# A change to a kernel

A Trainium2 kernel in raw Bass. Each change is traced through the code before it is run; then its result is given, and at the end why.

## The inputs

From the reference program:

~~~python
D_MODEL = 1024
BATCH = 1
SEQ = 256
DEPTH = 1
N_MEM = 256
D_MIX = D_MODEL
N_HEADS_A = 8
N_KV_A = 2
HEAD_DIM_A = 64
GQA_GROUP = N_HEADS_A // N_KV_A
WINDOW = 128
BLOCK = 128
NUM_BUCKETS = 32
MAX_EXACT = NUM_BUCKETS // 2
MAX_DISTANCE = 128
N_HEADS_B = 4
HEAD_DIM_B = 128
CHUNK = 128
CONV_WIDTH = 4
N_HEADS_X = 4
HEAD_DIM_X = D_MODEL // N_HEADS_X
N_GROUPS = 4
EXPERTS_PER_GROUP = 8
N_EXPERTS = N_GROUPS * EXPERTS_PER_GROUP
TOP_K = 2
D_EXPERT = 512
EPS = 1e-6
NEG_INF = -1e30
W_A_Q = N_HEADS_A * HEAD_DIM_A
W_A_KV = N_KV_A * HEAD_DIM_A
W_B = N_HEADS_B * HEAD_DIM_B
IN_WIDTHS = (W_A_Q, W_A_KV, W_A_KV, W_B, W_B, W_B, W_B, N_HEADS_B, N_HEADS_B)
D_IN = sum(IN_WIDTHS)
IN_SPLITS = tuple(int(c) for c in np.cumsum(IN_WIDTHS)[:-1])
kernel_name = 'hymba_swa_mlstm_hmoe_layer'
~~~

The reference program's inputs, by name, type and shape:

~~~text
x: float32 [1, 256, 1024]
mem: float32 [1, 256, 1024]
rel_bias_table: float32 [32, 8]
norm_mix: float32 [1, 1024]
w_in: float32 [1, 1024, 2824]
attn_sinks: float32 [1, 8]
conv_w: float32 [1, 4, 1, 1024]
conv_b: float32 [1, 1024]
gate_bias_i: float32 [1, 4]
gate_bias_f: float32 [1, 4]
mlstm_norm: float32 [1, 512]
w_out: float32 [1, 1024, 1024]
norm_cross: float32 [1, 1024]
norm_mem: float32 [1, 1024]
w_cq: float32 [1, 1024, 1024]
w_ck: float32 [1, 1024, 1024]
w_cv: float32 [1, 1024, 1024]
w_co: float32 [1, 1024, 1024]
norm_moe: float32 [1, 1024]
w_router_group: float32 [1, 1024, 4]
b_router_group: float32 [1, 4]
w_router_expert: float32 [1, 1024, 32]
b_router_expert: float32 [1, 32]
w_exp_gate: float32 [1, 32, 1024, 512]
w_exp_up: float32 [1, 32, 1024, 512]
w_exp_down: float32 [1, 32, 512, 1024]
norm_final: float32 [1024]
~~~

## The kernel

This version passes the check below. Parts that the changes do not touch are left out, as marked.

~~~python
from contextlib import ExitStack
import concourse.bass as bass
from concourse import mybir
F32 = mybir.dt.float32
I32 = mybir.dt.int32
ALU = mybir.AluOpType
ACT = mybir.ActivationFunctionType
AX_X = mybir.AxisListType.X
P = 128
T = 256
NT = T // P
D = 1024
KD = D // P
# ... lines 14 to 24 left out
RING = 6
# ... lines 26 to 28 left out
K_ID, K_TRIU, K_STRICT, K_MTS, K_MST, K_ONES, K_SLOT, K_RG, K_RE = (
    0, 128, 256, 384, 512, 640, 768, 896, 900)
K_ALL = 932
R_MIX, R_CROSS, R_MEM, R_MOE, R_MLSTM, R_CW, R_CB, R_ALL = 0, 8, 16, 24, 32, 36, 68, 76
B_ALL = 8 + 8 + 36
ORDER_OF_JOBS = """
    dve rows xT0a xT0b xT1a xT1b gates    act U0    dve bcum    act U1 bias    dve R0 R1
# ... lines 36 to 44 stand in the diff
        if word in ("dve", "act"):
# ... lines 46 to 56 stand in the diff
        out[name] = (bank, seen.get(bank, 0), last.get(bank))
        seen[bank] = seen.get(bank, 0) + 1
        freed[bank, by] = freed.get((bank, by), 0) + 1
        last[bank] = (by, freed[bank, by])
    return out, last
class Lane:
    def __init__(self, eng, chain):
        self.eng, self.chain, self.count, self.last = eng, chain, {}, None
    def did(self, ins, sem=None):
        sem = self.chain if sem is None else sem
        self.count[sem.name] = self.count.get(sem.name, 0) + 1
        ins.then_inc(sem, 1)
        self.last = (sem, self.count[sem.name])
    def settle(self):
        self.eng.wait_ge(*self.last)
def hymba_layer(nc, x, mem, rel_bias_table, w_in, w_out, w_cq, w_ck, w_cv, w_co, w_exp_gate, w_exp_up,
                w_exp_down, norm_final, vectors, biases, routers, const_tile, const_bands, out):
    jobs, last_of_bank = job_table()
    with ExitStack() as ctx:
        def sb(name, shape, dt=F32):
            return ctx.enter_context(nc.sbuf_tensor(name, shape, dt))
        def sem(name):
            return ctx.enter_context(nc.semaphore(name))
        ring = [sb(f"ring{i}", [P, 8, 512]) for i in range(RING)]
# ... lines 81 to 89 left out
        hT = take(2048).rearrange("p (k t) -> p k t", k=KD)
# ... lines 91 to 93 left out
        hmT = hvo_f[:, 0:2048].rearrange("p (k t) -> p k t", k=KD)
# ... lines 95 to 107 left out
        wg8 = take(64).rearrange("p (k c) -> p k c", k=KD)
        wr = take(8 * 36).rearrange("p (k c) -> p k c", k=KD)
        cst = take(K_ALL)
        vecs = take(R_ALL)
# ... lines 112 to 137 left out
        gbias, sinks, rbias = small[:, 0:8], small[:, 8:16], small[:, 16:52]
# ... lines 139 to 146 left out
        def c3(ap, a):
            return ap.rearrange("p (a b) -> p a b", a=a)
        ident = cst[:, K_ID:K_ID + 128]
        ones = cst[:, K_ONES:K_ONES + 128]
        def over(ap, n):
            return ap.unsqueeze(2).to_broadcast([ap.shape[0], ap.shape[1], n])
        def again(ap, m):
            return ap.unsqueeze(1).to_broadcast([ap.shape[0], m, ap.shape[1]])
        bank = [ctx.enter_context(nc.psum_tensor(f"bank{i}", [P, 512], F32)) for i in range(8)]
        skew = nc.dram_tensor("skew_dram", [HA, P, 384], F32, kind="Internal").ap()
        s_x = [sem(f"s_x{t}") for t in range(NT)]
        s_mem, s_rows, s_cst, s_small = sem("s_mem"), sem("s_rows"), sem("s_cst"), sem("s_small")
# ... lines 159 to 165 stand in the diff
        c_dve, c_act, c_pool, c_pe = sem("c_dve"), sem("c_act"), sem("c_pool"), sem("c_pe")
        s_mean, s_root = sem("s_mean"), sem("s_root")
# ... lines 168 to 179 left out
        s_sig, s_hb = sem("s_sig"), sem("s_hb")
        s_z, s_pe_a, s_pn = sem("s_z"), sem("s_pe_a"), sem("s_pn")
# ... lines 182 to 188 stand in the diff
            eng.wait_ge(s_filled[b], before + 1)
            return bank[b]
        def freed(name, by):
            assert (name, jobs[name][0], by) in JOBS
            return s_freed[jobs[name][0], by]
# ... lines 194 to 199 left out
        N_PL = len(places)
        HVO = 6
        gain_f = hvo_f[:, 0:1024]
        hT_f = hT.rearrange("p k t -> p (k t)")
        xe, gu = hT_f[:, 0:1024].rearrange("p (k s) -> p k s", k=KD), [hT_f[:, 1024:1536], hT_f[:, 1536:2048]]
# ... lines 205 to 217 left out
        lg, gx, gq, ohg, el, eq, oh1, oh2, sel, posr = (
            r3(36), r3(4), r3(4), r3(4), r3(32), r3(32), r3(32), r3(32), r3(32), r3(32))
        gmax, gsum, mr, e1, e2, rr, g1, g2 = (r3(1) for _ in range(8))
# ... lines 221 to 225 left out
        s_we = [[sem(f"s_we{i}_{h}") for h in range(2)] for i in range(N_PL)]
# ... lines 227 to 251 left out
        def load_half(sp, e, which, place, half):
# ... lines 253 to 255 left out
            dst = places[place % N_PL][:, 4 * half:4 * half + 4, :].rearrange("p a b -> p (a b)").rearrange("p (k n) -> p k n", k=k // 2)
            sp.dma_start(dst, src).then_inc(s_we[place % N_PL][half], 16)
        def reached(eng, sem_, n):
            if not isinstance(n, int) or n > 0:
                eng.wait_ge(sem_, n)
        ORDER = ((0, 0), (0, 1), (1, 0), (1, 1), (0, 2), (1, 2))
        LAP = N_PL // 2
        def moe_sync(sp):
            def load(pair, j, n, halves=(0, 1)):
# ... lines 265 to 277 stand in the diff
                    for half in range(2):
                        for jj in (j, j + 1):
                            if half == 0:
                                sem_, count = ((s_gu, 2 * G - 2), (s_down, G - 1), (s_gu, 2 * G - 1))[j // 2]
                                reached(sp, sem_, count)
# ... lines 283 to 285 left out
            with sp.Fori(1, 3) as r:
                for i in range(LAP):
                    one_pair(LAP * r + i + 1, LAP * r + i + 1, i)
            sp.wait_ge(s_cnt, 1)
            with sp.If(sp.value_load(cmaxi[0:1, 0:1], min_val=0, max_val=T) > SLOTS):
                with sp.Fori(1, BLOCKS) as blk:
                    sp.wait_ge(s_down, PAIRS * blk)
                    for j in range(6):
                        load(0, j, j)
                    with sp.Fori(0, 3) as r:
                        for i in range(LAP):
                            one_pair(PAIRS * blk + LAP * r + i + 1, LAP * r + i + 1, i)
                sp.wait_ge(s_down, PAIRS * BLOCKS - 1)
            sp.wait_ge(s_down, PAIRS - 1)
            sp.dma_start(gain_f, norm_final.partition_broadcast(P)).then_inc(s_gain, 16)
            for t in range(NT):
                for half in range(2):
                    cols = slice(half * 512, (half + 1) * 512)
# ... lines 304 to 311 stand in the diff
            did(nc.scalar.activation(rr, rr, ACT.Exp), s_route_e)
            def one_pair(G, blk, r=None, i=None, first=False):
                for e in range(2):
                    n = 2 * G + e + 1
                    act.wait_ge(s_gu, n)
                    act.wait_ge(s_t, n)
                    nc.scalar.copy(gu[e], bank[6][:, :]).then_inc(s_gue, 1)
                    act.wait_ge(s_t, n + 2)
                    g_t = bank[7][:, :].rearrange("p (f s) -> p f s", f=4)[:, :, 0:64]
                    nc.scalar.activation(E_f[e].rearrange("p (f s) -> p f s", f=4), g_t, ACT.Exp, scale=-1.0).then_inc(s_ee, 1)
                reached(act, s_down, G + 1)
                reached(act, s_comb, G)
                nc.scalar.copy(O[:, 0:512], bank[4][:, :])
                nc.scalar.copy(O[:, 512:1024], bank[5][:, :]).then_inc(s_o, 1)
            all_pairs(act, one_pair)
            nc.scalar.copy(mark[:, 0:1], ones[:, 0:1]).then_inc(s_all_o, 1)
            for t in range(NT):
                for half in range(2):
                    act.wait_ge(s_sum, 2 * t + half + 1)
                    cols = slice(half * 512, (half + 1) * 512)
                    did(nc.scalar.activation(xn[:, t, cols], x_sb[:, t, cols], ACT.Square, scale=D ** -0.5,
                                             accum_out=oms[:, 2 * t + half:2 * t + half + 1]), s_sq)
        def moe_pe(pe, open_job, close_job, transposes):
            pe.wait_ge(s_zero, 1)
            def clear_y(t):
                for i in (2 * t, 2 * t + 1):
# ... lines 338 to 358 stand in the diff
            nc.tensor.matmul(b[:, 0:32], strict, sel[:, 0, :], start=True, stop=True)
            nc.tensor.matmul(b[:, 32:64], ones, sel[:, 0, :], start=True, stop=False)
# ... lines 361 to 369 stand in the diff
                n = j if r is None else 6 * (i + 1) + j
                before = (10 if n % N_PL < 6 else 9) * blk
                lap = 0 if r is None else 3 * r
                pe.wait_ge(s_we[n % N_PL][half], 16 * (before + lap + n // N_PL + 1))
                return places[n % N_PL]
            def gather(G):
                reached(pe, s_pg, G + 1)
                for k in range(KD):
                    for t in range(NT):
                        mm = nc.tensor.matmul(bank[4 + k // 4][:, (k % 4) * P:(k % 4 + 1) * P], xn[:, t, k * P:(k + 1) * P],
                                              Pg[:, t, :], start=(t == 0), stop=(t == NT - 1))
                mm.then_inc(s_gat, 1)
            def gate_up(blk, r, i, e):
                for k in range(KD):
                    if k % 4 == 0:
                        w = [expert_half(blk, r, i, 2 * e + m, k // 4) for m in range(2)]
                    for half in range(2):
                        mm = nc.tensor.matmul(bank[6][64 * half:64 * half + 64, :], xe[:, k, 64 * e:64 * e + 64], w[half][:, k, :],
                                              start=(k == 0), stop=(k == KD - 1))
                mm.then_inc(s_gu, 1)
            def turn(G, e):
                reached(pe, s_gue, 2 * G + e + 1)
                reached(pe, s_h, 2 * G + e)
                for f in range(4):
                    mm = nc.tensor.transpose(bank[7][:, f * P:(f + 1) * P], gu[e][:, f * P:(f + 1) * P], ident)
                mm.then_inc(s_t, 1)
            def combine(t, half):
                return nc.tensor.matmul(bank[2 * t + half][:, :], ST[:, t * P:(t + 1) * P], O[:, half * 512:(half + 1) * 512],
# ... lines 398 to 400 left out
            def one_pair(G, blk, r=None, i=None, first=False):
# ... lines 402 to 406 left out
                turn(G, 0)
                gate_up(blk, r, i, 1)
                turn(G, 1)
                reached(pe, s_sg, G + 1)
                for t in range(NT):
                    mm = nc.tensor.transpose(bank[6][:, t * P:(t + 1) * P], Sg[:, t, :], ident)
# ... lines 413 to 422 left out
                for f in range(4):
                    if f % 2 == 0:
                        w = [expert_half(blk, r, i, 4 + e, f // 2)[:, :, :].rearrange("p a b -> p (a b)") for e in range(2)]
                    for half in range(2):
                        for e in range(2):
                            lo = f * 1024 + half * 512
                            mm = nc.tensor.matmul(bank[4 + half][64 * e:64 * e + 64, :], hE[e][:, f * 64:(f + 1) * 64],
# ... lines 430 to 433 left out
            pe.wait_ge(s_all_st, 1)
            for t in range(NT):
# ... lines 436 to 445 stand in the diff
            def wide(ap, n):
                return ap.to_broadcast([P, NT, n])
            def first_of(values, top, ranks, onehot):
                n = values.shape[2]
                tt(onehot, values, wide(top, n), ALU.is_equal)
                tt(onehot, onehot, again(ranks, NT), ALU.mult)
                did(V.tensor_reduce(mr, onehot, AX_X, ALU.max))
# ... lines 453 to 460 stand in the diff
            did(V.tensor_tensor(gx, lg[:, :, 0:4], wide(gmax, 4), ALU.subtract), s_route)
            first_of(lg[:, :, 0:4], gmax, ranks_g, ohg)
            did(V.tensor_scalar(ohg, ohg, 1.0, -NEG, ALU.subtract, ALU.mult))
            settle()
            for t in range(NT):
                did(V.tensor_tensor(c3(el[:, t, :], 4), c3(lg[:, t, 4:36], 4), over(ohg[:, t, :], EG), ALU.add))
# ... lines 467 to 470 left out
            did(V.scalar_tensor_tensor(eq, oh1, 2 * NEG, el, ALU.mult, ALU.add))
# ... lines 472 to 476 left out
            tt(sel, oh1, oh2, ALU.add, s_M)
            b = filled(dve, "pos")
            did(V.tensor_reduce(cmaxf, b[:, 64:96], AX_X, ALU.max))
            did(V.scalar_tensor_tensor(posr, c3(b[:, 0:64], 2), 1.0, sel, ALU.add, ALU.mult), s_pos)
            settle()
            did(V.tensor_scalar(posm[:, :, 0:NE], posr, -1.0, None, ALU.add))
            settle()
            def gates_and_blocks():
                for blk in range(1, BLOCKS + 1):
                    n = NE if blk < BLOCKS else 2
                    did(V.tensor_scalar(posm[:, :, blk * NE:blk * NE + n], posr[:, :, 0:n], -1.0 - blk * SLOTS, None, ALU.add))
                did(V.tensor_copy(cmaxi[:, :], cmaxf), s_cnt)
                dve.wait_ge(s_logit_e, 1)
                did(V.tensor_reduce(gsum, gq, AX_X, ALU.add))
                dve.wait_ge(s_route_e, 1)
                did(V.tensor_scalar(g1, rr, 1.0, None, ALU.add))
# ... lines 493 to 497 left out
                tt(oh1, oh1, wide(g1, 32), ALU.mult)
                tt(oh2, oh2, wide(g2, 32), ALU.mult)
                for blk in range(BLOCKS):
                    did(V.tensor_tensor(comb[:, :, blk * NE:(blk + 1) * NE], oh1, oh2, ALU.add))
                settle()
            slots = cst[:, K_SLOT:K_SLOT + 64]
            def select(G):
                for e in range(2):
                    for t in range(NT):
                        ins = V.tensor_scalar(Pg[:, t, 64 * e:64 * e + 64], slots, posm[:, t, bass.ds(2 * G + e, 1)], None, ALU.is_equal)
                ins.then_inc(s_pg, 1)
            def evacuate_gathered(G):
                reached(dve, s_gat, G + 1)
                for half in range(2):
                    ins = V.tensor_tensor(xe[:, 4 * half:4 * half + 4, :], c3(bank[4 + half][:, :], 4),
                                          over(vecs[:, R_MOE + 4 * half:R_MOE + 4 * half + 4], P), ALU.mult)
                ins.then_inc(s_xe, 1)
# ... lines 515 to 518 left out
            def one_pair(G, blk, r=None, i=None, first=False):
                step = [0]
                def chain(ins):
                    step[0] += 1
                    ins.then_inc(c_moe, 1)
# ... lines 524 to 527 left out
                for e in range(2):
                    for t in range(NT):
                        ins = V.tensor_scalar(Sg[:, t, 64 * e:64 * e + 64], slots, posm[:, t, bass.ds(2 * G + e, 1)],
                                              comb[:, t, bass.ds(2 * G + e, 1)], ALU.is_equal, ALU.mult)
                ins.then_inc(s_sg, 1)
                for e in range(2):
# ... lines 534 to 537 left out
                    turned = bank[7][:, :].rearrange("p (f s) -> p f s", f=4)
                    E4 = E_f[e].rearrange("p (f s) -> p f s", f=4)
                    chain(V.tensor_scalar(E_f[e], E_f[e], 1.0, None, ALU.add))
# ... lines 541 to 546 left out
                V.tensor_copy(ST, bank[6][:, 0:256]).then_inc(s_st, 1)
# ... lines 548 to 550 left out
            for t in range(NT):
                dve.wait_ge(s_y, t + 1)
                for half in range(2):
                    xs = x_sb[:, t, half * 512:(half + 1) * 512]
                    did(V.tensor_tensor(xs, xs, bank[2 * t + half][:, :], ALU.add), s_sum)
            dve.wait_ge(s_gain, 16)
            for t in range(NT):
                dve.wait_ge(s_sq, 2 * t + 2)
                did(V.scalar_tensor_tensor(ms[:, 8 + t:9 + t], oms[:, 2 * t:2 * t + 1], EPS, oms[:, 2 * t + 1:2 * t + 2],
                                           ALU.add, ALU.add), s_mean)
# ... lines 561 to 567 left out
        def _(sp):
            sp.dma_start(x_sb[:, 0, :], x[0, 0:P, :]).then_inc(s_x[0], 16)
            sp.dma_start(cst, const_tile).then_inc(s_cst, 16)
            sp.dma_start(x_sb[:, 1, :], x[0, P:T, :]).then_inc(s_x[1], 16)
            sp.dma_start(rows, vectors).then_inc(s_rows, 16)
            sp.dma_start(wg8, w_cols(w_in, C_G, 8)).then_inc(s_wgates, 16)
            sp.dma_start(small, biases.partition_broadcast(P)).then_inc(s_small, 16)
            front = [w_cols(w_in, C_QB, 512), w_cols(w_in, C_KB, 512), w_cols(w_in, C_QA, 512),
                     w_cols(w_in, C_KA, 256), w_cols(w_in, C_VB, 512), w_cols(w_in, C_OB, 512),
                     w_cols(w_ck, 0, 512), w_cols(w_ck, 512, 512), w_cols(w_cv, 0, 512),
                     w_cols(w_out, 0, 512), w_cols(w_out, 512, 512), w_cols(w_cq, 0, 512), w_cols(w_cq, 512, 512),
                     w_cols(w_cv, 512, 512), w_cols(w_co, 0, 512), w_cols(w_co, 512, 512)]
# ... lines 580 to 586 stand in the diff
                    sp.dma_start(table[0:32, :], rel_bias_table).then_inc(s_table, 16)
                    sp.dma_start(bands, const_bands).then_inc(s_table, 16)
                    sp.dma_start(mem_sb, mem[0].rearrange("(t p) d -> p t d", p=P)).then_inc(s_mem, 16)
                if q == 13:
                    sp.wait_ge(s_left, 1)
                    for half in range(2):
                        load_half(sp, 0, 0, 0, half)
                if q == 3:
                    sp.dma_start(wr, routers.rearrange("(k p) c -> p k c", p=P)).then_inc(s_router, 16)
            moe_sync(sp)
        @block.scalar
        def _(act):
            lane = Lane(act, c_act)
            did, settle = lane.did, lane.settle
            act.wait_ge(s_az, 1)
            did(nc.scalar.activation(az[:, 8:16], az[:, 0:8], ACT.Exp, scale=-1.0))
            settle()
            did(nc.scalar.activation(az[:, 0:8], az[:, 8:16], ACT.Ln, bias=1.0), s_l)
            def unit(n, dst):
                b = filled(act, f"U{n}")
                did(nc.scalar.copy(dst, b[:, :].rearrange("p (a b) -> p a b", a=2) if len(dst.shape) == 3 else b[:, :]),
                    freed(f"U{n}", "act"))
            def unit_done():
                settle()
                did(act.nop(), s_unit)
# ... lines 612 to 615 left out
            bk = filled(act, "bias")
            did(nc.scalar.copy(bias_sb, bk[0:8, 0:384]), freed("bias", "act"))
# ... lines 618 to 621 left out
            did(nc.scalar.activation(silu_e, y_f[:, 0:1024], ACT.Exp, scale=-1.0), s_silu_e)
# ... lines 623 to 632 left out
            did(nc.scalar.activation(em, em, ACT.Exp, scale=-1.0), s_em)
# ... lines 634 to 642 left out
            b6 = filled(act, "U6")
            did(nc.scalar.copy(kaT, b6[:, 0:256]))
            did(nc.scalar.copy(va, b6[:, 256:512].rearrange("p (t d) -> p t d", t=NT)), freed("U6", "act"))
# ... lines 646 to 654 left out
            b = filled(act, "kct")
            act.wait_ge(s_qk, 2)
            did(nc.scalar.copy(kct, b[:, :]), freed("kct", "act"))
            settle()
            did(act.nop(), s_kct)
# ... lines 660 to 663 left out
            def sigmoid_e(n, t):
                b = filled(act, f"U{n}")
                did(nc.scalar.activation(ob[:, t, :], b[:, :], ACT.Exp, scale=-1.0), freed(f"U{n}", "act"))
                settle()
                did(act.nop(), s_sig)
            sigmoid_e(9, 0)
            def pt_copy(name, dst):
                b = filled(act, name)
                did(nc.scalar.copy(dst, b[:, :]), freed(name, "act"))
# ... lines 673 to 675 left out
            did(act.nop(), s_pt)
            sigmoid_e(10, 1)
            def mix_a(t):
                b = filled(act, f"oA{t}")
                did(nc.scalar.copy(hT[:, 0:4, t * P:(t + 1) * P], b[:, :].rearrange("p (c i) -> p c i", c=4)),
                    freed(f"oA{t}", "act"))
                settle()
                did(act.nop(), s_mixA)
# ... lines 684 to 687 left out
            pt_copy("tA1a", PT_f[:, 0:512])
            pt_copy("tA1b", PT_f[:, 512:1024])
            unit(13, ckT[:, 4:6, :])
            pt_copy("tA1c", PT_f[:, 1024:1536])
            pt_copy("tA1d", PT_f[:, 1536:2048])
            settle()
            did(act.nop(), s_pt)
# ... lines 695 to 701 stand in the diff
            for t in range(NT):
                for half in range(2):
                    act.wait_ge(s_cm, 2 * t + half + 1)
                    b = filled(act, f"sX{t}{'ab'[half]}")
                    for g in range(2):
                        h = 2 * half + g
                        ins = nc.scalar.activation(
                            Z_f[:, (t * 4 + h) * 256:(t * 4 + h + 1) * 256], b[:, g * 256:(g + 1) * 256], ACT.Exp,
                            bias=cmax[:, t * 4 + h:t * 4 + h + 1], scale=DX ** -0.5,
                            accum_out=csum[:, t * 4 + h:t * 4 + h + 1])
                        did(ins, freed(f"sX{t}{'ab'[half]}", "act") if g else None)
                settle()
                did(act.nop(), s_cp)
# ... lines 715 to 717 left out
            for i in range(4):
                pt_copy(f"TX{i}", PT_f[:, i * 512:(i + 1) * 512])
                settle()
                did(act.nop(), s_cpt)
            for i in range(4):
                b = filled(act, f"oX{i}")
                did(nc.scalar.copy(hT[:, 2 * i:2 * i + 2, :], b[:, :].rearrange("p (c i) -> p c i", c=2)),
# ... lines 725 to 731 stand in the diff
                b, _, before = jobs[name]
                if before:
                    pe.wait_ge(s_freed[b, before[0]], before[1])
                return bank[b]
            def close_job(name, mm):
                mm.then_inc(s_filled[jobs[name][0]], 1)
            def slot(q):
                pe.wait_ge(s_ring[q % RING], 16 * (q // RING + 1))
                return ring[q % RING]
            def transposes(name, parts, n=128):
                b = open_job(name)
                for i, src in enumerate(parts):
                    mm = nc.tensor.transpose(b[:, i * n:(i + 1) * n], src, ident)
                close_job(name, mm)
            def unit_T(n, q, c0, src):
                w = slot(q)
                b = open_job(f"U{n}")
                for c in range(2):
                    for k in range(KD):
                        mm = nc.tensor.matmul(b[:, c * 256:(c + 1) * 256], w[:, k, c0 + c * 128:c0 + (c + 1) * 128],
                                              src[:, k, :], start=(k == 0), stop=(k == KD - 1))
                close_job(f"U{n}", mm)
                return mm
            def unit_N(n, q, t, src):
                w = slot(q)
                b = open_job(f"U{n}")
                for k in range(KD):
# ... lines 759 to 769 stand in the diff
            close_job("rows", nc.tensor.transpose(b[:, 0:R_ALL], rows, ident[0:R_ALL, 0:R_ALL]))
            for t in range(NT):
                pe.wait_ge(s_xn, t + 1)
                for half in range(2):
                    transposes(f"xT{t}{'ab'[half]}", [xn[:, t, (4 * half + k) * P:(4 * half + k + 1) * P] for k in range(4)])
            pe.wait_ge(s_hT, 4)
            pe.wait_ge(s_wgates, 16)
            b = open_job("gates")
            for t in range(NT):
                for k in range(KD):
                    mm = nc.tensor.matmul(b[:, t * 8:(t + 1) * 8], hT[:, k, t * P:(t + 1) * P], wg8[:, k, :],
                                          start=(k == 0), stop=(k == KD - 1))
            close_job("gates", mm)
            def row_of(name, diag, n):
                pe.wait_ge(s_diag, n)
                b = open_job(name)
                close_job(name, nc.tensor.matmul(b[:, :], ones, diag, start=True, stop=True))
            unit_T(0, 0, 0, hT)
            pe.wait_ge(s_logf, 1)
            b = open_job("bcum")
            for t in range(NT):
                nc.tensor.matmul(b[:, t * 4:(t + 1) * 4], cst[:, K_TRIU:K_TRIU + 128], lf[:, t * 4:(t + 1) * 4],
# ... lines 792 to 798 stand in the diff
            close_job("bias", nc.tensor.matmul(b[0:8, 0:384], table, bands, start=True, stop=True))
            row_of("R0", Dg[0], 1)
            row_of("R1", Dg[1], 2)
# ... lines 802 to 808 stand in the diff
                b = open_job(f"U{n}")
                for c in range(2):
                    for k in range(KD):
                        for half in range(2):
                            h = 4 * half + c0 + c
                            mm = nc.tensor.matmul(b[64 * half:64 * half + 64, c * 256:(c + 1) * 256],
                                                  w[:, k, h * DA:(h + 1) * DA], hT[:, k, :],
                                                  start=(k == 0), stop=(k == KD - 1))
# ... lines 817 to 823 stand in the diff
                nc.tensor.matmul(b[:, 0:256], w[:, k, 0:128], hT[:, k, :], start=(k == 0), stop=(k == KD - 1))
            for t in range(NT):
                for k in range(KD):
# ... lines 827 to 833 stand in the diff
                b = open_job(name)
                for c in range(4):
                    mm = nc.tensor.matmul(b[:, c * 128:(c + 1) * 128], qaT[64 * g:64 * g + 64, c, 0:P],
                                          kaT[64 * g:64 * g + 64, 0:P], start=True, stop=True)
                close_job(name, mm)
            def scores_b(t):
                b = open_job(f"sc{t}")
# ... lines 841 to 843 left out
                close_job(f"sc{t}", mm)
# ... lines 845 to 848 left out
            unit_N(7, 4, 0, hT)
            pe.wait_ge(s_memn, 1)
            for t in range(NT):
# ... lines 852 to 858 stand in the diff
                pe.wait_ge(s_unit, 4)
                if t:
                    pe.wait_ge(s_C, 1)
                    pe.wait_ge(s_q1, 1)
                b = open_job(f"num{t}")
# ... lines 864 to 869 left out
                close_job(f"num{t}", mm)
                b = open_job(f"den{t}")
# ... lines 872 to 876 left out
                close_job(f"den{t}", mm)
            numerator(0)
            def p_transposes(names, per):
                for i, name in enumerate(names):
                    transposes(name, [Z_f[:, (4 * i + j) * P:(4 * i + j + 1) * P] for j in range(4)])
# ... lines 882 to 888 stand in the diff
            for h in range(HB):
                mm = nc.tensor.matmul(b[:, h * P:(h + 1) * P], kct[:, h * P:(h + 1) * P], vb[:, 0, h * P:(h + 1) * P],
                                      start=True, stop=True)
            close_job("Cst", mm)
            b = open_job("nst")
            for h in range(HB):
                mm = nc.tensor.matmul(b[:, h:h + 1], kct[:, h * P:(h + 1) * P], w0[:, h:h + 1], start=True, stop=True)
            close_job("nst", mm)
            def scores_a1(i):
                name = f"sA1{'abcd'[i]}"
                b = open_job(name)
# ... lines 900 to 904 left out
                close_job(name, mm)
            def out_a(t):
                pe.wait_ge(s_pt, t + 1)
                b = open_job(f"oA{t}")
# ... lines 909 to 915 left out
                close_job(f"oA{t}", mm)
# ... lines 917 to 922 left out
            mix_b(0)
            pe.wait_ge(s_hmT, 4)
# ... lines 925 to 931 stand in the diff
            unit_T(13, 7, 0, hmT)
            transposes("tA1c", [Z_f[:, (8 + j) * P:(9 + j) * P] for j in range(4)])
# ... lines 934 to 940 stand in the diff
            pe.wait_ge(s_mixB, 2)
            for i, (q, t) in enumerate(((9, 0), (10, 0), (9, 1), (10, 1))):
                unit_N(19 + i, q, t, hT)
            def c_transposes(t):
                pe.wait_ge(s_x1n, t + 1)
                for half in range(2):
# ... lines 947 to 959 stand in the diff
                    name = f"sX{t}{'ab'[half]}"
                    b = open_job(name)
# ... lines 962 to 964 left out
                            mm = nc.tensor.matmul(b[:, g * 256:(g + 1) * 256], cqT[:, 2 * h + c, t * P:(t + 1) * P],
                                                  ckT[:, 2 * h + c, :], start=(c == 0), stop=(c == 1))
# ... lines 967 to 973 stand in the diff
                    pe.wait_ge(s_cpn, 2)
                transposes(f"TX{i}", [Z_f[:, (t * 4 + 2 * hp + g) * 256 + j * P:(t * 4 + 2 * hp + g) * 256 + (j + 1) * P]
                                      for g in range(2) for t in range(NT)])
            pe.wait_ge(s_unit, 6)
            for h in range(HX):
                pe.wait_ge(s_cpt, 2 * (h // 2) + 2)
                name = f"oX{h}"
                b = open_job(name)
# ... lines 982 to 986 left out
                                              start=(j == 0), stop=(j == NT - 1))
                close_job(name, mm)
# ... lines 989 to 996 stand in the diff
            nc.gpsimd.memset(mhalf, -0.5).then_inc(s_mhalf, 1)
            nc.gpsimd.memset(table, 1.0).then_inc(s_table1, 1)
# ... lines 999 to 1002 left out
            for i, (src, dst, lo, n) in enumerate(roots):
                pool.wait_ge(s_mean, i + 1)
                nc.gpsimd.tensor_tensor(dst[:, lo:lo + n], src[:, lo:lo + n], mhalf[:, 0:n], ALU.pow).then_inc(s_root, 1)
        @block.vector
        def _(dve):
            lane = Lane(dve, c_dve)
            did, settle = lane.did, lane.settle
            V = nc.vector
            def rms_rows(src, dst, lo, roots_before, data_sem, ready):
                for t in range(NT):
                    ready(t)
                    did(V.tensor_tensor_reduce(dst[:, t, :], src[:, t, :], src[:, t, :], 1.0, 0.0, ALU.mult, ALU.add,
                                               ss[:, lo + t:lo + t + 1]))
                    settle()
# ... lines 1017 to 1031 stand in the diff
            settle()
            to_feature_major("xT", hT, R_MIX, s_hT)
            dve.wait_ge(s_small, 16)
            b = filled(dve, "gates")
            did(V.tensor_tensor(c3(gl, 2), c3(b[:, 0:16], 2), again(gbias, 2), ALU.add), freed("gates", "dve"))
            settle()
            did(V.scalar_tensor_tensor(c3(az[:, 0:8], 2), c3(gl, 2)[:, :, 4:8], -1.0, c3(gl, 2)[:, :, 4:8], ALU.mult, ALU.max), s_az)
            dve.wait_ge(s_l, 1)
            did(V.scalar_tensor_tensor(c3(lf, 2), c3(gl, 2)[:, :, 4:8], 0.0, c3(az[:, 0:8], 2), ALU.min, ALU.subtract), s_logf)
            b = filled(dve, "bcum")
            did(V.tensor_copy(b_sb, b[:, 0:8]))
            did(V.tensor_copy(bL, b[:, 8:12]), freed("bcum", "dve"))
            settle()
            did(V.tensor_tensor(c3(a_sb, 2), c3(gl, 2)[:, :, 0:4], c3(b_sb, 2), ALU.subtract))
            settle()
            for t in range(NT):
                did(V.tensor_tensor(c3(Dg[t], 4), again(ident, 4), over(a_sb[:, 4 * t:4 * t + 4], P), ALU.mult), s_diag)
            dve.wait_ge(s_mem, 16)
            for t in range(NT):
                did(V.tensor_tensor_reduce(Z_f[:, 1024:2048], mem_sb[:, t, :], mem_sb[:, t, :], 1.0, 0.0, ALU.mult, ALU.add,
                                           ss[:, 2 + t:3 + t]))
                settle()
            did(V.tensor_scalar(ms[:, 2:4], ss[:, 2:4], 1.0 / D, EPS, ALU.mult, ALU.add), s_mean)
# ... lines 1055 to 1058 left out
            did(dve.nop(), s_memn)
            def conv(c0, n):
                dve.wait_ge(s_unit, n)
                for c in range(c0, c0 + 4):
                    did(V.tensor_scalar(y[:, c, :], u[:, c, 0:256], vecs[:, R_CW + c:R_CW + c + 1],
                                        vecs[:, R_CB + c:R_CB + c + 1], ALU.mult, ALU.add))
                for w in range(1, CONV):
                    settle()
                    for c in range(c0, c0 + 4):
                        did(V.scalar_tensor_tensor(y[:, c, :], u[:, c, w:w + 256],
                                                   vecs[:, R_CW + 8 * w + c:R_CW + 8 * w + c + 1], y[:, c, :],
                                                   ALU.mult, ALU.add))
                settle()
                did(dve.nop(), s_conv)
            def silu(c0, n, scale):
                yy = y_f[:, c0 * 256:(c0 + 4) * 256]
                dve.wait_ge(s_silu_e, n)
                did(V.tensor_scalar(silu_e, silu_e, 1.0, None, ALU.add))
# ... lines 1077 to 1079 left out
                did(V.scalar_tensor_tensor(yy, yy, scale, silu_e, ALU.mult, ALU.mult))
                settle()
                did(dve.nop(), s_qk)
            def row_max(t):
                b = filled(dve, f"R{t}")
# ... lines 1085 to 1162 left out
            def head_out(t, sig_done):
# ... lines 1164 to 1169 left out
                db = filled(dve, f"den{t}")
                dve.wait_ge(s_em, 1)
                h4 = slice(4 * t, 4 * t + 4)
                did(V.tensor_copy(dd[:, h4], db[:, 0:4]), freed(f"den{t}", "dve"))
# ... lines 1174 to 1180 left out
                did(V.tensor_tensor(c3(o, 4), c3(o, 4), over(dd[:, h4], P), ALU.mult))
                settle()
                did(V.tensor_tensor(o, o, nb[:, :], ALU.mult), freed(f"num{t}", "dve"))
# ... lines 1184 to 1186 left out
                did(V.tensor_reduce(hss[:, h4], c3(Dg[0], 4), AX_X, ALU.add))
                settle()
                did(V.tensor_scalar(hms[:, h4], hss[:, h4], 1.0 / DB, EPS, ALU.mult, ALU.add), s_mean)
                dve.wait_ge(s_root, 4 + t)
                did(V.tensor_tensor(c3(o, 4), c3(o, 4), over(hrs[:, h4], P), ALU.mult), s_hb)
            head_out(0, 1)
            b = filled(dve, "Cst")
            did(V.tensor_copy(Cs, b[:, :]), freed("Cst", "dve"))
            b = filled(dve, "nst")
            did(V.tensor_copy(n_sb, b[:, 0:4]), freed("nst", "dve"))
            settle()
            did(dve.nop(), s_C)
            dve.wait_ge(s_filled[jobs["tA0b"][0]], jobs["tA0b"][1] + 1)
# ... lines 1200 to 1204 left out
            def mix_b(t):
                name = f"hb{t}T"
                b = filled(dve, name)
                did(V.tensor_tensor(hT[:, 4:8, t * P:(t + 1) * P], c3(b[:, :], 4), over(vecs[:, R_MLSTM:R_MLSTM + 4], P),
                                    ALU.mult), freed(name, "dve"))
                settle()
                did(dve.nop(), s_mixB)
# ... lines 1212 to 1215 left out
            did(dve.nop(), s_left)
            def residual(n0, t):
                for half in range(2):
                    name = f"U{n0 + 2 * t + half}"
                    b = filled(dve, name)
                    xs = x_sb[:, t, half * 512:(half + 1) * 512]
# ... lines 1222 to 1228 stand in the diff
                    o = slice(t * 4 + 2 * half, t * 4 + 2 * half + 2)
                    did(V.tensor_reduce(cmax[:, o], c3(b[:, :], 2), AX_X, ALU.max))
                    settle()
                    did(V.tensor_scalar(cmax[:, o], cmax[:, o], -DX ** -0.5, None, ALU.mult), s_cm)
            for t in range(NT):
# ... lines 1234 to 1238 left out
                did(V.tensor_tensor(z, z, over(csum[:, o], 256), ALU.mult), s_cpn)
            def residual_co(t):
                residual(27, t)
# ... lines 1242 to 1248 stand in the diff
    import math
    import numpy as np
# ... lines 1251 to 1296 left out
~~~

## The check

Each version is built for the chip and then run in the instruction-level simulator with its race detector on. The run must end, and the outputs must be finite and agree with the reference within bounds. A version can fail by a data race, a semaphore race, a deadlock, NaN or inf, wrong values, a read of memory that it has not written, or a refusal by the build. The simulator fills memory that was never written with NaN and refuses most reads of bytes that still belong to an earlier tile.

## Change 1, to the kernel above

~~~diff
--- before.py
+++ after.py
@@ -36,9 +36,10 @@
     act U2    dve Mb0    act U3    dve Mb1    act U4 U5 U6    dve sA0a sA0b    act kct    dve sc0 sc1
     act U7    dve mT0a mT0b mT1a mT1b    act U8 U9    dve num0 den0    act tA0a tA0b U10
     dve Cst nst sA1a sA1b sA1c sA1d    act oA0    dve hb0T    act U11    dve num1 den1
-    act U12 tA1a tA1b U13 tA1c tA1d    dve hb1T    act U14 oA1 U15    dve U19 U20 U21 U22 cT0a cT0b
-    act U16    dve cT1a cT1b    act U23 U24 U25 U26 sX0a sX0b sX1a sX1b U17 U18 TX0 TX1 TX2 TX3
-    oX0 oX1 oX2 oX3    dve U27 U28 U29 U30 zT0a zT0b zT1a zT1b logit pos"""
+    act U12 tA1a tA1b U13 tA1c tA1d    dve hb1T    act U14 oA1 U15    dve U19 U20 U21 U22    act cT0a cT0b
+    U16    dve cT1a    act cT1b    U23 U24 U25 U26 sX0a sX0b sX1a sX1b U17 U18 TX0 TX1 TX2 TX3
+    oX0 oX1 oX2 oX3    dve U27 U28 U29 U30    act zT0a zT0b    dve zT1a    act zT1b
+    dve logit0 logit1 pos"""
 def list_jobs():
     turn, by, out = {True: 0, False: 0}, None, []
     for word in ORDER_OF_JOBS.split():
@@ -46,11 +47,12 @@
             by = word
             continue
         wide = word[0] in "UTx"
-        bank = {"logit": 4, "pos": 5}.get(word, turn[wide] % 4 + (0 if wide else 4))
+        bank = {"logit0": 4, "logit1": 5, "pos": 6}.get(word, turn[wide] % 4 + (0 if wide else 4))
         turn[wide] += 1
         out.append((word, bank, by))
     return out
 JOBS = list_jobs()
+LAST_UNIT = ["U1", "U3", "U5", "U6", "U8", "U10", "U12", "U14", "U16", "U21", "U22", "U24", "U26", "U18", "U29", "U30"]
 def job_table():
     seen, freed, last, out = {}, {}, {}, {}
     for name, bank, by in JOBS:
@@ -159,7 +161,6 @@
         s_table = sem("s_table")
         s_wgates, s_router = sem("s_wgates"), sem("s_router")
         s_ring = [sem(f"s_ring{i}") for i in range(RING)]
-        s_slot_used = sem("s_slot_used")
         s_filled = [sem(f"s_filled{i}") for i in range(8)]
         s_freed = {(i, e): sem(f"s_freed{i}_{e}") for i in range(8) for e in ("dve", "act")}
         s_skew, s_T = sem("s_skew"), sem("s_T")
@@ -182,7 +183,7 @@
         s_pt, s_mixA, s_mixB = sem("s_pt"), sem("s_mixA"), sem("s_mixB")
         s_hc, s_cm, s_cp, s_cpn, s_cpt, s_co = (
             sem("s_hc"), sem("s_cm"), sem("s_cp"), sem("s_cpn"), sem("s_cpt"), sem("s_co"))
-        s_x1n, s_x2n, s_hz = sem("s_x1n"), sem("s_x2n"), sem("s_hz")
+        s_x1n, s_x2n, s_hz, s_hc_act, s_hz_act = sem("s_x1n"), sem("s_x2n"), sem("s_hz"), sem("s_hc_act"), sem("s_hz_act")
         s_out = sem("s_out")
         def filled(eng, name):
             b, before, _ = jobs[name]
@@ -265,13 +266,14 @@
                 e, which = ORDER[j]
                 for half in halves:
                     load_half(sp, 2 * pair + e, which, n, half)
-            for n, sem_, count in ((1, s_slot_used, 11), (2, s_slot_used, 12), (3, s_slot_used, 13),
-                                   (5, s_slot_used, 14),
-                                   (4, s_slot_used, 14),
-                                   (6, s_slot_used, 14),
-                                   (7, s_co, 1),
-                                   (8, s_slot_used, 15), (9, s_slot_used, 16)):
-                sp.wait_ge(sem_, count)
+            for n, q in ((1, 10), (2, 11), (3, 12), (5, 13),
+                         (4, 13),
+                         (6, 13),
+                         (7, None), (8, 14), (9, 15)):
+                if q is None:
+                    sp.wait_ge(s_co, 1)
+                else:
+                    filled(sp, LAST_UNIT[q])
                 load(n // 6, n % 6, n)
             def one_pair(G, pair, i, first_j=0):
                 for j in range(first_j, 6, 2):
@@ -304,8 +306,10 @@
                     sp.wait_ge(s_outn, 2 * t + half + 1)
                     sp.dma_start(out[0, t * P:(t + 1) * P, cols], xn[:, t, cols]).then_inc(s_out, 16)
             sp.wait_ge(s_out, 64)
-        def moe_act(act, lane):
+        def moe_act(act, lane, evacuate):
             did, settle = lane.did, lane.settle
+            for name in ("zT0a", "zT0b", "zT1b"):
+                evacuate(name, hT, R_MOE, s_hz_act)
             act.wait_ge(s_route, 1)
             did(nc.scalar.activation(gq, gx, ACT.Exp), s_logit_e)
             act.wait_ge(s_route, 2)
@@ -338,21 +342,19 @@
                     before = last_of_bank[i]
                     pe.wait_ge(s_freed[i, before[0]], before[1])
                     nc.tensor.matmul(bank[i][:, :], zeros[:, 0:P], zeros, start=True, stop=True)
+            pe.wait_ge(s_router, 16)
             for t in range(NT):
                 pe.wait_ge(s_x2n, t + 1)
                 for half in range(2):
                     transposes(f"zT{t}{'ab'[half]}", [xn[:, t, (4 * half + k) * P:(4 * half + k + 1) * P] for k in range(4)])
-                if t == 0:
-                    clear_y(0)
-            pe.wait_ge(s_hz, 4)
-            pe.wait_ge(s_router, 16)
-            b = open_job("logit")
-            for t in range(NT):
+                pe.wait_ge(s_hz_act, (2, 3)[t])
+                if t:
+                    pe.wait_ge(s_hz, 1)
+                b = open_job(f"logit{t}")
                 for k in range(KD):
-                    mm = nc.tensor.matmul(b[:, t * 36:(t + 1) * 36], hT[:, k, t * P:(t + 1) * P], wr[:, k, :],
-                                          start=(k == 0), stop=(k == KD - 1))
-            close_job("logit", mm)
-            clear_y(1)
+                    mm = nc.tensor.matmul(b[:, 0:36], hT[:, k, t * P:(t + 1) * P], wr[:, k, :], start=(k == 0), stop=(k == KD - 1))
+                close_job(f"logit{t}", mm)
+            clear_y(0)
             pe.wait_ge(s_M, 1)
             b = open_job("pos")
             strict = cst[:, K_STRICT:K_STRICT + 128]
@@ -361,9 +363,8 @@
             nc.tensor.matmul(b[:, 32:64], strict, sel[:, 1, :], start=False, stop=True)
             nc.tensor.matmul(b[:, 64:96], ones, sel[:, 0, :], start=True, stop=False)
             close_job("pos", nc.tensor.matmul(b[:, 64:96], ones, sel[:, 1, :], start=False, stop=True))
-            for i in (6, 7):
-                before = last_of_bank[i]
-                pe.wait_ge(s_freed[i, before[0]], before[1])
+            clear_y(1)
+            pe.wait_ge(s_freed[7, last_of_bank[7][0]], last_of_bank[7][1])
             for i in range(2):
                 pe.nop().then_inc(s_t, 1)
             def expert_half(blk, r, i, j, half):
@@ -436,10 +437,10 @@
                 for half in range(2):
                     mm = combine(t, half)
                 mm.then_inc(s_y, 1)
-        def moe_dve(dve, lane, rms_rows, to_feature_major):
+        def moe_dve(dve, lane, rms_rows, evacuate):
             did, settle = lane.did, lane.settle
             V = nc.vector
-            to_feature_major("zT", hT, R_MOE, s_hz)
+            evacuate("zT1a", hT, R_MOE, s_hz)
             def tt(o, a, b, op, sem_=None):
                 did(V.tensor_tensor(o, a, b, op), sem_)
                 settle()
@@ -453,8 +454,9 @@
                 settle()
                 tt(onehot, onehot, wide(mr, n), ALU.is_equal)
             ranks_g, ranks_e = cst[:, K_RG:K_RG + 4], cst[:, K_RE:K_RE + 32]
-            b = filled(dve, "logit")
-            did(V.tensor_tensor(lg, c3(b[:, 0:72], 2), again(rbias, NT), ALU.add), freed("logit", "dve"))
+            for t in range(NT):
+                b = filled(dve, f"logit{t}")
+                did(V.tensor_tensor(lg[:, t, :], b[:, 0:36], rbias, ALU.add), freed(f"logit{t}", "dve"))
             settle()
             did(V.tensor_reduce(gmax, lg[:, :, 0:4], AX_X, ALU.max))
             settle()
@@ -580,7 +582,7 @@
             assert len(front) == FRONT
             for q, src in enumerate(front):
                 if q >= RING:
-                    sp.wait_ge(s_slot_used, q - RING + 1)
+                    filled(sp, LAST_UNIT[q - RING])
                 sp.dma_start(ring[q % RING][:, :, 0:src.shape[2]], src).then_inc(s_ring[q % RING], 16)
                 if q == 0:
                     sp.wait_ge(s_table1, 1)
@@ -695,7 +697,19 @@
             unit(14, ckT[:, 6:8, :])
             mix_a(1)
             unit(15, cv[:, 0, 0:512])
+            def evacuate(name, dst, r, data_sem):
+                t, half = int(name[2]), "ab".index(name[3])
+                b = filled(act, name)
+                for k in range(4):
+                    ins = nc.scalar.activation(dst[:, 4 * half + k, t * P:(t + 1) * P], b[:, k * P:(k + 1) * P], ACT.Copy,
+                                               scale=vecs[:, r + 4 * half + k:r + 4 * half + k + 1])
+                    did(ins, freed(name, "act") if k == 3 else None)
+                settle()
+                did(act.nop(), data_sem)
+            evacuate("cT0a", hT, R_CROSS, s_hc_act)
+            evacuate("cT0b", hT, R_CROSS, s_hc_act)
             unit(16, cv[:, 1, 0:512])
+            evacuate("cT1b", hT, R_CROSS, s_hc_act)
             for i in range(4):
                 unit(23 + i, cqT[:, 2 * i:2 * i + 2, :])
             unit_done()
@@ -725,7 +739,7 @@
                     freed(f"oX{i}", "act"))
             settle()
             did(act.nop(), s_co)
-            moe_act(act, lane)
+            moe_act(act, lane, evacuate)
         @block.tensor
         def _(pe):
             def open_job(name):
@@ -759,11 +773,6 @@
                     mm = nc.tensor.matmul(b[:, :], src[:, k, t * P:(t + 1) * P], w[:, k, :],
                                           start=(k == 0), stop=(k == KD - 1))
                 close_job(f"U{n}", mm)
-            def used_after(name, slots=1):
-                b, before, _ = jobs[name]
-                pe.wait_ge(s_filled[b], before + 1)
-                for _ in range(slots):
-                    pe.nop().then_inc(s_slot_used, 1)
             pe.wait_ge(s_cst, 16)
             pe.wait_ge(s_rows, 16)
             b = open_job("rows")
@@ -792,7 +801,6 @@
                                  start=True, stop=True)
             close_job("bcum", nc.tensor.matmul(b[:, 8:12], ones, lf[:, 0:4], start=True, stop=True))
             unit_T(1, 0, 256, hT)
-            used_after("U1")
             pe.wait_ge(s_table1, 1)
             pe.wait_ge(s_table, 32)
             b = open_job("bias")
@@ -802,7 +810,6 @@
             unit_T(2, 1, 0, hT)
             row_of("Mb0", Dg[0], 3)
             unit_T(3, 1, 256, hT)
-            used_after("U3")
             row_of("Mb1", Dg[1], 4)
             def unit_qa(n, c0):
                 w = slot(2)
@@ -817,7 +824,6 @@
                 close_job(f"U{n}", mm)
             unit_qa(4, 0)
             unit_qa(5, 2)
-            used_after("U5")
             w = slot(3)
             b = open_job("U6")
             for k in range(KD):
@@ -827,7 +833,6 @@
                     mm = nc.tensor.matmul(b[:, 256 + t * P:256 + (t + 1) * P], hT[:, k, t * P:(t + 1) * P],
                                           w[:, k, 128:256], start=(k == 0), stop=(k == KD - 1))
             close_job("U6", mm)
-            used_after("U6")
             pe.wait_ge(s_unit, 3)
             for g in range(2):
                 name = f"sA0{'ab'[g]}"
@@ -852,7 +857,6 @@
                 for half in range(2):
                     transposes(f"mT{t}{'ab'[half]}", [mem_sb[:, t, (4 * half + k) * P:(4 * half + k + 1) * P] for k in range(4)])
             unit_N(8, 4, 1, hT)
-            used_after("U8")
             unit_N(9, 5, 0, hT)
             def numerator(t):
                 pe.wait_ge(s_P, t + 1)
@@ -882,7 +886,6 @@
             pe.wait_ge(s_pn, 1)
             p_transposes(["tA0a", "tA0b"], 4)
             unit_N(10, 5, 1, hT)
-            used_after("U10")
             pe.wait_ge(s_vw, 1)
             pe.wait_ge(s_kct, 1)
             b = open_job("Cst")
@@ -925,7 +928,6 @@
             unit_T(11, 6, 0, hmT)
             numerator(1)
             unit_T(12, 6, 256, hmT)
-            used_after("U12")
             pe.wait_ge(s_pn, 2)
             transposes("tA1a", [Z_f[:, j * P:(j + 1) * P] for j in range(4)])
             transposes("tA1b", [Z_f[:, (4 + j) * P:(5 + j) * P] for j in range(4)])
@@ -934,7 +936,6 @@
             transposes("tA1d", [Z_f[:, (12 + j) * P:(13 + j) * P] for j in range(4)])
             mix_b(1)
             unit_T(14, 7, 256, hmT)
-            used_after("U14")
             out_a(1)
             unit_N(15, 8, 0, hmT)
             pe.wait_ge(s_mixA, 2)
@@ -947,13 +948,11 @@
                     transposes(f"cT{t}{'ab'[half]}", [xn[:, t, (4 * half + k) * P:(4 * half + k + 1) * P] for k in range(4)])
             c_transposes(0)
             unit_N(16, 8, 1, hmT)
-            used_after("U16", 3)
             c_transposes(1)
-            pe.wait_ge(s_hc, 4)
+            pe.wait_ge(s_hc, 1)
+            pe.wait_ge(s_hc_act, 3)
             for i, (q, c) in enumerate(((11, 0), (11, 256), (12, 0), (12, 256))):
                 unit_T(23 + i, q, c, hT)
-                if c:
-                    used_after(f"U{23 + i}")
             pe.wait_ge(s_unit, 5)
             for t in range(NT):
                 for half in range(2):
@@ -967,7 +966,6 @@
                     close_job(name, mm)
             unit_N(17, 13, 0, hmT)
             unit_N(18, 13, 1, hmT)
-            used_after("U18")
             for i in range(4):
                 j, hp = i % 2, i // 2
                 if i == 0:
@@ -989,8 +987,6 @@
             pe.wait_ge(s_co, 1)
             for i, (q, t) in enumerate(((14, 0), (15, 0), (14, 1), (15, 1))):
                 unit_N(27 + i, q, t, hT)
-                if t:
-                    used_after(f"U{27 + i}")
             moe_pe(pe, open_job, close_job, transposes)
         @block.gpsimd
         def _(pool):
@@ -1017,15 +1013,17 @@
                     did(V.tensor_scalar(ms[:, lo + t:lo + t + 1], ss[:, lo + t:lo + t + 1], 1.0 / D, EPS, ALU.mult, ALU.add), s_mean)
                     dve.wait_ge(s_root, roots_before + t + 1)
                     did(V.tensor_scalar(dst[:, t, :], src[:, t, :], rs[:, lo + t:lo + t + 1], None, ALU.mult), data_sem)
+            def evacuate(name, dst, r, data_sem):
+                t, half = int(name[2]), "ab".index(name[3])
+                b = filled(dve, name)
+                did(V.tensor_tensor(dst[:, 4 * half:4 * half + 4, t * P:(t + 1) * P], c3(b[:, :], 4),
+                                    over(vecs[:, r + 4 * half:r + 4 * half + 4], P), ALU.mult), freed(name, "dve"))
+                settle()
+                did(dve.nop(), data_sem)
             def to_feature_major(names, dst, r, data_sem):
                 for t in range(NT):
-                    for half in range(2):
-                        name = names + f"{t}{'ab'[half]}"
-                        b = filled(dve, name)
-                        did(V.tensor_tensor(dst[:, 4 * half:4 * half + 4, t * P:(t + 1) * P], c3(b[:, :], 4),
-                                            over(vecs[:, r + 4 * half:r + 4 * half + 4], P), ALU.mult), freed(name, "dve"))
-                        settle()
-                        did(dve.nop(), data_sem)
+                    for half in "ab":
+                        evacuate(f"{names}{t}{half}", dst, r, data_sem)
             rms_rows(x_sb, xn, 0, 0, s_xn, lambda t: dve.wait_ge(s_x[t], 16))
             b = filled(dve, "rows")
             did(V.tensor_copy(vecs, b[:, 0:R_ALL]), freed("rows", "dve"))
@@ -1222,7 +1220,7 @@
                     did(V.tensor_tensor(xs, xs, b[:, :], ALU.add), freed(name, "dve"))
                 settle()
             rms_rows(x_sb, xn, 4, 5, s_x1n, lambda t: residual(19, t))
-            to_feature_major("cT", hT, R_CROSS, s_hc)
+            evacuate("cT1a", hT, R_CROSS, s_hc)
             for t in range(NT):
                 for half in range(2):
                     b = filled(dve, f"sX{t}{'ab'[half]}")
@@ -1242,7 +1240,7 @@
                 if t == 0:
                     did(V.memset(zeros, 0.0), s_zero)
             rms_rows(x_sb, xn, 6, 7, s_x2n, residual_co)
-            moe_dve(dve, lane, rms_rows, to_feature_major)
+            moe_dve(dve, lane, rms_rows, evacuate)
 _INS = ["x", "mem", "rel_bias_table", "w_in", "w_out", "w_cq", "w_ck", "w_cv", "w_co",
         "w_exp_gate", "w_exp_up", "w_exp_down", "norm_final"]
 def constants():
~~~

### Trace

1. The hunks in order.
 - Job table: `cT0a cT0b cT1b`, `zT0a zT0b zT1b` move to `act`; `logit` becomes `logit0 logit1`, banks 4 and 5; `pos` moves from bank 5 to 6; new list `LAST_UNIT`.
 - Semaphores: `s_slot_used` goes; `s_hc_act`, `s_hz_act` are new.
 - `moe_sync`: waits on `s_slot_used` become `filled(sp, LAST_UNIT[q])`.
 - `moe_act`: three `evacuate` calls into `hT`.
 - `moe_pe`: the router product is split per row tile; `clear_y(0)` and `clear_y(1)` move; the bank 6 wait goes.
 - `moe_dve`: `zT1a` only, then two `lg` additions.
 - `sp` front: `filled(sp, LAST_UNIT[q - RING])`.
 - Scalar block: a new `evacuate` from activations with a per-partition scale; calls for `cT`.
 - PE: `used_after` and its calls go; the `s_hc` wait of 4 becomes `s_hc` 1 plus `s_hc_act` 3.
 - DVE: `evacuate` split out of `to_feature_major`.

2. Banks. `wide = word[0] in "UTx"` sends everything else to `turn % 4 + 4`. Counting narrow jobs from zero: rows 0, gates 1, bcum 2, bias 3, R0 R1 4-5, Mb0 Mb1 6-7, sA0 8-9, kct 10, sc 11-12, mT 13-16, num0 17, den0 18, tA0 19-20, Cst 21, nst 22, sA1 23-26, oA0 27, hb0T 28, num1 29, den1 30, tA1a to tA1d 31-34, hb1T 35, oA1 36, cT 37-40, sX 41-44, oX 45-48, zT 49-52. So cT0a, cT0b, cT1a, cT1b take banks 5, 6, 7, 4, and zT0a, zT0b, zT1a, zT1b also take 5, 6, 7, 4. The word order has not changed, so no earlier job changes its bank.

3. Ring reuse: does each named unit really end the use of its slot? q0 U1, q1 U3, q2 U5, q3 U6, q4 U8, q5 U10, q6 U12, q7 U14 match the removed `used_after` calls. q8 is U16. q9 and q10 are read by `((9, 0), (10, 0), (9, 1), (10, 1))` as U19 to U22, so U21 and U22 are last. q11 and q12 end with U24 and U26, q13 with U18, q14 and q15 with U29 and U30. The list is right. `s_filled[b]` is raised by the unit's last matmul, and the Trainium skill's TensorE page says matmuls complete in program order, so the reads of the slot are finished. The counters only rise and only PE raises them, so several waiters do no harm.

4. Old counts against new in `moe_sync`: count 11 came when `used_after("U16", 3)` covered q8, q9 and q10; the new entry `(1, 10)` waits for U22, the last reader of q10. 12, 13, 14 were U24, U26, U18, now q11, q12, q13. 15 and 16 were U29 and U30. `s_co` stays. This closes.

5. The `cT` handover. PE issues cT0a, cT0b, U16, cT1a, cT1b. ACT runs unit 15, cT0a, cT0b, unit 16, cT1b, the same order for its own jobs. DVE runs both residuals, then cT1a. cT1a opens bank 7 after hb1T, cT1b bank 4 after oA1, both issued earlier. `pe.wait_ge(s_hc, 1)` and `pe.wait_ge(s_hc_act, 3)` match one and three signals. Could ACT overwrite `hT` while U19 to U22 read it? PE's transposes follow U22 in program order, and ACT waits on `s_filled` of cT0a, so those reads are done. The two engines write disjoint parts of `hT`: ACT has k 0-7 for t=0 and 4-7 for t=1; DVE has 0-3 for t=1.

6. The ACT operand: `scale=vecs[:, r + 4 * half + k:r + 4 * half + k + 1]` is a `[P,1]` SBUF operand, which the Trainium skill's ScalarE page allows. `vecs` comes from DVE's copy of `rows`; the chain through `s_x1n`, PE and `s_filled` orders it before the read. Each call settles before its signalling nop. The column sum `lg[:, t, :]` takes 36 from PSUM and 36 from `rbias`, so shapes agree.

7. `moe_pe`, first trip, t=0. PE waits `s_x2n` 1, issues zT0a into bank 5 and zT0b into bank 6, and waits `s_hz_act` 2. ACT evacuates those two and gives both signals, so PE goes on to `open_job("logit0")`. Which release does that wait for?

8. `open_job` takes `b, _, before = jobs[name]` and waits `s_freed[b, before[0]]` for `before[1]`. `before` is `last.get(bank)` while walking the table. The table reads `act zT0a zT0b dve zT1a act zT1b dve logit0 logit1 pos`, so on bank 4 the entry before logit0 is zT1b, job 52, released by ACT.

9. The number: ACT releases of bank 4 in table order are tA0b 1, tA1b 2, oA1 3, cT1b 4, sX1b 5, oX3 6, zT1b 7. logit0 therefore waits for `s_freed[4, act] >= 7`. Before zT1b is evacuated the count can reach only 6.

10. Can ACT supply the seventh? Its third call, `evacuate("zT1b", ...)`, waits for `s_filled[4]`. Thirteen jobs precede zT1b on bank 4 (jobs 0, 4, 8, and so on to 48), so it waits for 14. By the table the fourteenth fill is PE's transpose of zT1b, in the t=1 trip of the same loop; in PE's own order logit0's fill comes first on bank 4, and both come after `open_job("logit0")`. PE's program cannot go past its wait. PE waits for ACT's release of zT1b and ACT waits for a fourteenth fill of bank 4, which PE issues only after that wait. No other engine raises either semaphore: releases on `(4, act)` come from ACT and `s_filled` from `close_job` on PE.

11. Could an earlier arrangement avoid it? The old code issued all four transposes before its single `logit` job, so waiting on zT1b was harmless there. The split now issues logit0 between zT0b and zT1a, against the table's order, and bank 4 is the one that zT1b holds. The cycle does not depend on timing.

12. Remaining places. logit1 on bank 5 follows zT0a, already released. `pos` on bank 6 follows zT0b, also released. The last job on bank 7 is zT1a, so the single remaining bank 7 wait names a real release, and bank 6 is covered by the later `pos`. `clear_y` on banks 0 to 3 waits for the residual releases of U27 to U30. These would be sound if PE reached them.

13. Weighing: the ring waits, the shared `hT` writes and the counts of `s_hc`, `s_hc_act` and `s_hz_act` close. The one fault is PE waiting at logit0 for ACT's seventh release of bank 4, while ACT's seventh release needs a fill of bank 4 that PE issues later. It is certain on every schedule, and nothing earlier in the printed lines fails first. The forecast is a deadlock.

Verdict before the run: it deadlocks (chance of passing: 3 in 100).

### Result

The version deadlocked.

~~~text
DeadlockException: Deadlock detected!
simulate(): machine quiescent with 44 timeline(s) still parked — deadlock:
  core 0 I-120: parked on SemWait { wait: SyncWait { sync_type: semaphore, id: 232, ant_name: Some("s_gu"), wait_mode: sem_ge_imm, wait_value: Some(1), wait_reg: None }, receive_overhead_ns: 0 }
  core 0 I-1918: parked on SemWait { wait: SyncWait { sync_type: semaphore, id: 132, ant_name: Some("s_freed4_act"), wait_mode: sem_ge_imm, wait_value: Some(7), wait_reg: None }, receive_overhead_ns: 29 }
  core 0 I-3439: parked on SemWait { wait: SyncWait { sync_type: semaphore, id: 145, ant_name: Some("s_mean"), wait_mode: sem_ge_imm, wait_value: Some(10), wait_reg: None }, receive_overhead_ns: 35 }
[cut]
~~~

## Trying a fix

Steps 8 to 10 found this: I-1918, parked on s_freed4_act for 7, is PE at `open_job("logit0")`, needing zT1b's release. The table must match PE's issue order, and DVE evacuates zT1a before logit0, so logit0 needs a bank other than zT1a's; pos signals no s_freed and keeps bank 6.

~~~diff
--- before.py
+++ after.py
@@ -39,6 +39,6 @@
     act U12 tA1a tA1b U13 tA1c tA1d    dve hb1T    act U14 oA1 U15    dve U19 U20 U21 U22    act cT0a cT0b
     U16    dve cT1a    act cT1b    U23 U24 U25 U26 sX0a sX0b sX1a sX1b U17 U18 TX0 TX1 TX2 TX3
-    oX0 oX1 oX2 oX3    dve U27 U28 U29 U30    act zT0a zT0b    dve zT1a    act zT1b
-    dve logit0 logit1 pos"""
+    oX0 oX1 oX2 oX3    dve U27 U28 U29 U30    act zT0a zT0b    dve logit0 zT1a    act zT1b
+    dve logit1 pos"""
 def list_jobs():
     turn, by, out = {True: 0, False: 0}, None, []
@@ -48,5 +48,5 @@
             continue
         wide = word[0] in "UTx"
-        bank = {"logit0": 4, "logit1": 5, "pos": 6}.get(word, turn[wide] % 4 + (0 if wide else 4))
+        bank = {"logit0": 7, "logit1": 5, "pos": 6}.get(word, turn[wide] % 4 + (0 if wide else 4))
         turn[wide] += 1
         out.append((word, bank, by))
~~~

logit0 takes bank 7 after oX2; zT1a takes bank 4 after oX3, zT1b bank 5 after zT0a, logit1 bank 5 after zT1b. Each wait names a release obtainable before its issue. The final bank 7 wait names logit0's DVE release, and pos follows zT0b on bank 6. The risk is a fault in the expert phase, which the deadlock hid; the printed waits there look sound. Chance of passing: 88 in 100.

The patched version passed the check.

The run confirms that moving `logit0` ahead of zT1a in the table and onto bank 7 removes the cycle, and that no later fault trips the check; it was not run on a chip. The patch cures the fault. It adds no real order: the waits for zT1b and `logit1` on bank 5 name releases that the `s_hz_act` waits already cover. No part of the change is given up. Parts of the expert phase are left out above, so for those lines only the run speaks.

## Why change 1 failed

The deciding rule is in the kernel's `job_table` and `open_job`: a job waits for the release of the job listed before it on its bank, so on each bank the table has to follow PE's issue order. Before the change, PE issued all four transposes ahead of the single `logit` job, as the table lists them.

A chip would hang as well, since the cycle lies in the kernel's own waits; the Trainium skill's page on hangs names unsatisfiable waits as a cause.

The trace in hindsight. The forecast was right and the cause was the real one. Steps 8 to 10 decided it, and a recount gives the same seven releases and the same thirteen earlier jobs on bank 4. The ring waits of steps 3 and 4 and the `cT` handover of step 5 stand unchanged in the patched version, so the simulator accepts them there; that settles nothing about a chip.

To carry over. When a job is split, moved or given to another engine, compare the tensor engine's actual issue order, and the order in which the other engines evacuate, with the static job table on each bank. A job must not wait for the release of a job that the same engine fills only later.
